# A change to a kernel

A Trainium2 kernel in Tile for eight cores. Each change is traced through the code before it is run; then its result is given, and at the end why.

## The inputs

From the reference program:

~~~python
D_MODEL = 2048
BATCH = 1
SEQ = 512
DEPTH = 1
D_MIX = D_MODEL
D_LRU = D_MIX // 2
D_RWKV = D_MIX - D_LRU
LRU_HEADS = 4
LRU_HEAD_DIM = D_LRU // LRU_HEADS
CONV_WIDTH = 4
LRU_C = 8.0
RWKV_HEAD_DIM = 64
RWKV_HEADS = D_RWKV // RWKV_HEAD_DIM
W_LORA = 64
A_LORA = 64
G_LORA = 160
RWKV_PROJ_W = 3 * D_RWKV + W_LORA + A_LORA + G_LORA
IN_W = 2 * D_LRU + RWKV_PROJ_W
D_FF = -(-8 * D_MODEL // (3 * 256)) * 256
N_MOD = 6
RMS_EPS = 1e-6
GN_EPS = 64e-5
L2_EPS = 1e-12
kernel_name = "hybrid_rglru_rwkv7_adaln_layer"
_IN_SPLITS = [D_LRU, 2 * D_LRU]
_RWKV_SPLITS = [int(s) for s in np.cumsum([D_RWKV, D_RWKV, D_RWKV, W_LORA, A_LORA])]
_first_inputs = setup_float32
~~~

The reference program's inputs, by name, type and shape, before any split over the cores:

~~~text
x: bfloat16 [1, 512, 2048]
c: bfloat16 [1, 2048]
w_ada: bfloat16 [1, 2048, 12288]
b_ada: bfloat16 [1, 12288]
norm_mix_g: bfloat16 [1, 2048]
w_in: bfloat16 [1, 2048, 5408]
conv_w: bfloat16 [1, 4, 1024]
conv_b: bfloat16 [1, 1024]
lru_wa: bfloat16 [1, 4, 256, 256]
lru_ba: bfloat16 [1, 1024]
lru_wx: bfloat16 [1, 4, 256, 256]
lru_bx: bfloat16 [1, 1024]
lru_lambda: bfloat16 [1, 1024]
rwkv_mu: bfloat16 [1, 3360]
rwkv_w0: bfloat16 [1, 1024]
rwkv_w2: bfloat16 [1, 64, 1024]
rwkv_a0: bfloat16 [1, 1024]
rwkv_a2: bfloat16 [1, 64, 1024]
rwkv_g2: bfloat16 [1, 160, 1024]
rwkv_k_k: bfloat16 [1, 1024]
rwkv_k_a: bfloat16 [1, 1024]
rwkv_r_k: bfloat16 [1, 16, 64]
rwkv_ln_g: bfloat16 [1, 1024]
rwkv_ln_b: bfloat16 [1, 1024]
w_out: bfloat16 [1, 2048, 2048]
norm_ffn_g: bfloat16 [1, 2048]
w_gu: bfloat16 [1, 2048, 11264]
w_down: bfloat16 [1, 5632, 2048]
final_norm_g: bfloat16 [2048]
~~~

## The kernel

This version passes the check below. Parts that the changes do not touch are left out, as marked.

~~~python
import concourse.bass as bass
from concourse import mybir
BF = mybir.dt.bfloat16
F32 = mybir.dt.float32
ACT = mybir.ActivationFunctionType
OP = mybir.AluOpType
AX = mybir.AxisListType
R8 = ("core_a", "core_b", "hbm")
GRP = [list(range(8))]
P = 128
T = 512
EXPM = -0.6065306597126334
# ... lines 13 to 26 left out
def bc(ap, shape):
    return ap.broadcast_to(shape)
def kernel(tc, ins, outs):
    nc = tc.nc
    v, s, g, pe, sy = nc.vector, nc.scalar, nc.gpsimd, nc.tensor, nc.sync
    ds = bass.ds
# ... lines 33 to 36 left out
    ):
# ... lines 38 to 41 left out
        def B(i, shape=None, dt=F32):
            cnt[0] += 1
            return psp.tile(shape or [P, 512], dt, name=f"b{i}_{cnt[0]}", offset=i * 2 * K)
        def L(shape, dt, name, off):
            return big.tile(shape, dt, name=name, offset=int(off * K))
        xnA = L([P, 8, 16, 64], BF, "xnA", 0)
# ... lines 48 to 51 left out
        xs = L([P, 16, 64], BF, "xs", 43)
        hT = L([P, 16, 514], BF, "hT", 48)
        wlo = L([P, 16, 288], BF, "wlo", 64.5)
        wk = L([P, 16, P], BF, "wk", 73.5)
        wr = L([P, 16, P], BF, "wr", 77.5)
        wv = L([P, 16, P], BF, "wv", 81.5)
        wlru = L([P, 16, P], BF, "wlru", 85.5)
        wgt = L([P, 16, P], BF, "wgt", 89.5)
        ya = L([P, 8, T], BF, "ya", 94)
        yb = L([P, 8, T], BF, "yb", 102)
        u_all = L([P, 8, T], BF, "u_all", 110)
        wout = L([P, 16, 256], BF, "wout", 118)
        lo_all = L([P, 3, 8, 64], BF, "lo_all", 126)
# ... lines 65 to 67 left out
        bdb = cst.tile([P, P], BF, name="bdb")
        cent = cst.tile([P, P], BF, name="cent")
# ... lines 70 to 80 left out
        pid = nc.partition_id()
# ... lines 82 to 85 left out
        def ld(dst, src, after=(), depth=3):
            i = sy.dma_start(out=dst, in_=src)
            for a_ in after:
                tc.add_manual_dep(raw(i), iname(a_), DEP, reason="order")
            if len(lds) >= depth:
                tc.add_manual_dep(raw(i), iname(lds[-depth]), DEP, reason="throttle")
            lds.append(i)
            return i
        def ldt(dst, src, **kw):
            return sy.dma_start(out=dst, in_=src)
        tokt = cst.tile([1, 16], F32, name="tokt")
        ntok = [0]
        def token():
            i = g.memset(tokt[:, ntok[0]:ntok[0] + 1], 0.0)
            ntok[0] += 1
            return i
# ... lines 102 to 107 left out
        wada = ins["w_ada"][0].rearrange("(p k) (m c) -> p k m c", k=16, m=6)
# ... lines 109 to 112 left out
        xin = ins["x"][0].rearrange("(a p) f -> p a f", p=P)
# ... lines 114 to 118 left out
        for i, n in enumerate(("rwkv_k_k", "rwkv_k_a", "rwkv_w0", "rwkv_a0")):
            g.dma_start(out=row2[6 + i:7 + i], in_=ins[n][0:1])
        g.dma_start(out=row2[10:14], in_=ins["conv_w"][0])
        win = ins["w_in"][0].rearrange("(k p) c -> p k c", p=P)
        def wload(w_, o_, after=(), n=2):
            e_ = 16 // n
            for q in range(n):
                ld(w_[:, q * e_:(q + 1) * e_], win[:, q * e_:(q + 1) * e_, ds(pid * P + o_, P)], after)
        w2p = cst.tile([P, P], BF, name="w2p")
        a2p = cst.tile([P, P], BF, name="a2p")
        g2a = cst.tile([P, P], BF, name="g2a")
        g2b = cst.tile([P, P], BF, name="g2b")
        row3 = cst.tile([7, P], BF, name="row3")
        wa_ = cst.tile([P, 2, P], BF, name="wa_")
        wx_ = cst.tile([P, 2, P], BF, name="wx_")
        xown = cst.tile([P, 4, 256], BF, name="xown")
        fgb = cst.tile([P, 256], BF, name="fgb")
        gfb = cst.tile([P, 256], BF, name="gfb_b")
        v.memset(w2p[64:128], 0.0)
        v.memset(a2p[0:64], 0.0)
        v.memset(g2b[0:96], 0.0)
        v.tensor_copy(idb[:], idf[:])
        v.tensor_scalar(nidb[:], idf[:], -1.0, None, OP.mult)
        v.memset(bdb[:], 0.0)
        v.memset(bdb[0:64, 0:64], 1.0)
        v.memset(bdb[64:128, 64:128], 1.0)
        v.tensor_scalar(bd64[:], bdb[:], 1.0 / 64, None, OP.mult)
        v.tensor_tensor(cent[:], idb[:], bd64[:], OP.subtract)
        mAK = cst.tile([P, 2, 64], BF, name="mAK")
        mAB = cst.tile([P, 2, 64], BF, name="mAB")
        mPN = cst.tile([P, 64], BF, name="mPN")
        id2 = cst.tile([P, 64], BF, name="id2")
        for a in range(2):
            h_ = slice(64 * a, 64 * a + 64)
            v.tensor_copy(mAK[h_], mk2[h_, :, h_])
            v.tensor_scalar(mAB[h_], mk2[h_, :, h_], -1.0, None, OP.mult)
            v.tensor_scalar(mPN[h_], mkn[h_, h_], -1.0, None, OP.mult)
            v.tensor_copy(id2[h_], idb[h_, h_])
# ... lines 157 to 159 left out
        v.memset(gne[:], 64e-5)
        v.memset(rme[:], 1e-6)
        nhf = cst.tile([P, 1], F32, name="nhf")
        v.memset(nhf[:], -0.5)
# ... lines 164 to 170 stand in the diff
            inc = cx.remote_dma_broadcast_einops(dst, src, remote_sem=sm, repeat=pat)
# ... lines 172 to 177 stand in the diff
        v.scalar_tensor_tensor(junk[:, 1152:2048], xo[:, 1152:2048], 1.0, xo[:, 1152:2048], OP.mult, OP.mult, accum_out=ssq[:, 1:2])
        v.tensor_tensor(rsx[:], ssq[:, 0:1], ssq[:, 1:2], OP.add)
        v.tensor_scalar(rsx[:], rsx[:], 1.0 / 2048, 1e-6, OP.mult, OP.add)
        g.tensor_tensor(rsx[:], rsx[:], nhf[0:64], OP.pow)
        v.tensor_scalar(xo[:], xo[:], rsx[:], None, OP.mult)
        pxt = B(0, [P, 16, 64], BF)
        for k in range(16):
# ... lines 185 to 191 stand in the diff
        pe.matmul(pr1[:, 12:16], lhsT=nrow[:], rhs=idb[0:4, 0:4], start=True, stop=True)
        col1 = cst.tile([P, 16], F32, name="col1")
        v.tensor_copy(col1[:], pr1[:, 0:16])
        bada = col1[:, 0:12].rearrange("p (t m) -> p m t", t=2)
        gmx, gfn = col1[:, 12:14], col1[:, 14:16]
        pa = B(7)
# ... lines 198 to 201 left out
                              start=k == 0, stop=k == 15)
        mod4 = cst.tile([P, 2, 2], F32, name="mod4")
        v.tensor_tensor(mod4[:], pa[:, 0:4].rearrange("p (m t) -> p m t", m=2), bada[:, 0:2], OP.add)
# ... lines 205 to 215 stand in the diff
            G_ = gsa[:, k // 2, 0, k % 2:k % 2 + 1]
            S_ = gsa[:, k // 2, 1, k % 2:k % 2 + 1]
            o_ = hT[:, k, 2:514].rearrange("p (r t) -> p r t", r=8)
            if k % 3 < 2:
                v.tensor_scalar(o_, xnA[:, :, k], G_, S_, OP.mult, OP.add)
            else:
                s.activation(o_, xnA[:, :, k], ACT.Identity, bias=S_, scale=G_)
        wa2 = L([P, 16, 4, 256], BF, "wa2", 0)
        rec_cm = tc.sbuf_pool(name="rec", bufs=1)
        rec = rec_cm.__enter__()
        def h1(n):
            return rec.tile([P, T], BF, tag="h1", bufs=10, name=n)
        def R_(shape, dt, n):
            return rec.tile(shape, dt, name=n)
        def l2(n):
            return rec.tile([P, T], F32, tag="l2", bufs=5, name=n)
        prf = cst.tile([P, 24], F32, name="prf")
        pr2 = B(6)
        pe.matmul(pr2[:, 0:14], lhsT=row2[:], rhs=idb[0:14, 0:14], start=True, stop=True)
        v.tensor_copy(prf[:, 0:14], pr2[:, 0:14])
        omu = cst.tile([P, 6], F32, name="omu")
        v.tensor_scalar(omu[:], prf[:, 0:6], -1.0, 1.0, OP.mult, OP.add)
        ka1 = cst.tile([P, 1], F32, name="ka1")
        v.tensor_scalar(ka1[:], prf[:, 7:8], -1.0, 1.0, OP.mult, OP.add)
        def pc(i):
            return prf[:, i:i + 1]
        MU, KK, KA, W0, A0, CW, CB, BA, BX, LAM, LNG, LNB, RKP = 0, 6, 7, 8, 9, 10, 14, 15, 16, 17, 18, 19, 20
# ... lines 243 to 250 stand in the diff
            v.scalar_tensor_tensor(out[:, 1:T], src[:, 0:T - 1], pc(MU + i), tmp[:, 1:T], OP.mult, OP.add)
        mixA = L([P, T], F32, "mixA", 35)
        mixB = L([P, T], F32, "mixB", 37)
        rn = L([P, T], F32, "rn", 39)
        sw = L([P, T], F32, "sw", 41)
        Gp = L([P, T], F32, "Gp", 43)
# ... lines 257 to 298 stand in the diff
        v.tensor_scalar(kkr[:], km[:], pc(KK), None, OP.mult)
# ... lines 300 to 318 stand in the diff
        s.activation(E3p[:, :, 1:65], Gp[:].rearrange("p (c t) -> p c t", t=64), ACT.Exp, scale=EXPM)
        s.activation(E2[:], Gp[:], ACT.Exp, scale=-EXPM)
# ... lines 321 to 412 stand in the diff
                    o_ = slice((h * 4 + j) * 64, (h * 4 + j) * 64 + 64)
                    for a in range(2):
                        pe.matmul(pPn[hsl[a], o_], lhsT=PT[hsl[a], h, j], rhs=PN[hsl[a], h, j], start=True, stop=True)
            if pPt is not None:
                for h in range(2):
                    for j in range(4):
                        o_ = slice((h * 4 + j) * 64, (h * 4 + j) * 64 + 64)
                        for a in range(2):
                            pe.matmul(pPt[hsl[a], o_], lhsT=PN[hsl[a], h, j], rhs=PT[hsl[a], h, j], start=True, stop=True)
            nPN = rot("PN")
            v.tensor_copy(nPN[:].rearrange("p h j t -> p (h j t)"), pPn[:])
            PN = nPN
            if pPt is not None:
                nPT = rot("PT")
                s.copy(nPT[:].rearrange("p h j t -> p (h j t)"), pPt[:])
                PT = nPT
            for h in range(2):
                for j in range(4):
                    o_ = slice((h * 4 + j) * 64, (h * 4 + j) * 64 + 64)
                    for a in range(2):
                        pe.matmul(pTT[hsl[a], o_], lhsT=PN[hsl[a], h, j], rhs=TTb[hsl[a], h, j], start=False, stop=True,
                                  skip_group_check=True)
# ... lines 435 to 476 stand in the diff
                for a in range(2):
                    pe.matmul(pX[hsl[a], j, h], lhsT=TTb[hsl[a], h, j], rhs=RA[hsl[a], j, h].rearrange("p w x -> p (w x)"),
                              start=True, stop=True)
# ... lines 480 to 492 stand in the diff
                    bk, kk_ = btok[hsl[a], j, hsl[h]], ktok[hsl[a], j, hsl[h]]
                    vv = vt[hsl[a], j, hsl[h]]
# ... lines 495 to 511 stand in the diff
        Sb = rec.tile([P, 64], BF, tag="Sb", bufs=8, name="Sb")
        v.tensor_copy(Sb[:], NDc[:, 0])
        DD = cst.tile([P, 8], F32, name="DD")
        v.tensor_tensor(DD[:, 0:7], eG[:, 0:7], eG[:, 1:8], OP.mult)
        def ft(n):
            return rec.tile([P, 64], F32, tag=n, bufs=2, name=n)
        qD = ft("qD")
# ... lines 519 to 525 stand in the diff
            Sbs.append(Sb)
            if c < 6:
                ee = ft("ee")
                v.scalar_tensor_tensor(ee[:], qD[:], eG[:, c + 1:c + 2], NDc[:, c + 1], OP.mult, OP.add)
            v.scalar_tensor_tensor(Sb[:], pS[:, 0:64], eG[:, c:c + 1], qD[:], OP.mult, OP.add)
# ... lines 531 to 541 stand in the diff
            for j in range(4):
# ... lines 543 to 551 stand in the diff
        fsc = cst.tile([P, 1], F32, name="fsc")
        def ystate(cs_):
            for c in cs_:
                a, j = c % 2, c // 2
                for h in range(2):
                    i_ = pe.matmul(pY[hsl[h], a, j * 64:j * 64 + 64], lhsT=Sbs[c][hsl[h]], rhs=RTc[hsl[h], c], start=False,
                                   stop=True, skip_group_check=True)
                    tc.add_manual_dep(raw(i_), iname(fence[0]), DEP, reason="row tiles share a bank")
        def gn(hf):
            hs = slice(hf * 256, hf * 256 + 256)
# ... lines 562 to 629 stand in the diff
            for t in range(2):
                for k in range(16):
                    pe.matmul(pm[:, m * 2 + t:m * 2 + t + 1], lhsT=wa2[:, k, m, t * P:(t + 1) * P], rhs=cs[:, k:k + 1],
                              start=k == 0, stop=k == 15)
        mod6 = cst.tile([P, 3, 2], F32, name="mod6")
        v.tensor_tensor(mod6[:], pm[:, 0:6].rearrange("p (m t) -> p m t", m=3), bada[:, 2:5], OP.add)
        shf = cst.tile([P, 2], BF, name="shf")
        v.tensor_copy(shf[:], mod6[:, 1])
        Gf = cst.tile([P, 2], F32, name="Gf")
        v.scalar_tensor_tensor(Gf[:], mod6[:, 2], 1.0, gfn, OP.add, OP.mult)
        bcast(cc, shfa[:], shf[:], "R p t -> S p R t", sem[4])
        bcast(cc, yb[:, :, 0:256], ybo[:, 0:256], "R p t -> S p R t", sem[6])
        gn(1)
        bcast(cc, yb[:, :, 256:512], ybo[:, 256:512], "R p t -> S p R t", sem[7])
        cc1.__exit__(None, None, None)
        wguA = L([P, 16, 4, P], BF, "wguA", 32)
        wguB = L([P, 16, 7, P], BF, "wguB", 64.5)
        guin = ins["w_gu"][0].rearrange("(k p) c -> p k c", p=P)
        def gload(dst, o_, n):
            for q in range(2):
                src = guin[:, 8 * q:8 * q + 8, ds(pid * 704 + o_, n)]
                ld(dst[:, 8 * q:8 * q + 8], src if n <= P else src.rearrange("p k (m c) -> p k m c", c=P))
# ... lines 652 to 660 left out
        ld(wa2[:, :, 3], wada[:, :, 5, ds(pid * 256, 256)])
# ... lines 662 to 664 left out
        x2T = L([P, 2, T], F32, "x2T", 110)
        zz = L([P, 2, T], BF, "zz", 114)
        sqz = L([P, 2, T], BF, "sqz", 116)
        rsb = L([P, T], F32, "rsb", 126)
        ssg = cst.tile([8, T], F32, name="ssg")
        ssl = cst.tile([1, T], F32, name="ssl")
# ... lines 671 to 683 stand in the diff
        v.tensor_copy(z_all[:, :, :, 1], shfa[:])
        toks = []
        for hf in range(2):
            hs = slice(hf * 256, hf * 256 + 256)
            for t in range(2):
                for k in range(8):
                    pe.matmul(po[t][:, hs], lhsT=wout[:, 8 + k, t * P:(t + 1) * P], rhs=yb[:, k, hs], start=False, stop=k == 7,
                              skip_group_check=True)
                v.scalar_tensor_tensor(x2T[:, t, hs], po[t][:, hs], mod6[:, 0, t:t + 1], xoT[:, t, hs], OP.mult, OP.add)
                s.activation(sqz[:, t, hs], x2T[:, t, hs], ACT.Square)
                v.tensor_scalar(zz[:, t, hs], x2T[:, t, hs], Gf[:, t:t + 1], None, OP.mult)
            bcast(cc, z_all[:, :, :, 2 + hf * 256:258 + hf * 256], zz[:, :, hs], "R p t s -> S p R t s", sem[hf])
            toks.append(token())
            pss = B(5)
            for t in range(2):
                pe.matmul(pss[:, 0:256], lhsT=onb[:], rhs=sqz[:, t, hs], start=t == 0, stop=t == 1)
# ... lines 700 to 706 stand in the diff
        v.tensor_tensor(gfc[:], pgf[:, 0:256], gfb[:], OP.add)
        wd = L([P, 8, 5, 256], BF, "wd", 0)
        wdh = L([P, 4, 256], BF, "wdh", 20)
        x2k = L([P, 4, 256], F32, "x2k", 22)
        wdin = ins["w_down"][0].rearrange("(r q) f -> r q f", r=8)
        wdp = wdin.rearrange("(a b) q f -> b q a f", b=2)
        for b in range(2):
            ld(wdh[64 * b:64 * b + 64], wdp[b, 640:704])
        for r in range(8):
            ld(wd[:, r], wdin[r, 0:640].rearrange("(i p) f -> p i f", p=P))
# ... lines 717 to 719 left out
        act_all = ffn.tile([P, 8, 5, T], BF, name="act_all")
        act_h = ffn.tile([P, 9, T], BF, name="act_h")
        ca = tc.collective(replica_groups=GRP, shared_outs=[act_all[:], act_h[:]], sems=2)
        cc = ca.__enter__()
        sem = list(cc.sems)
# ... lines 725 to 729 left out
        def rstd(h2):
            hs2 = slice(h2 * 256, h2 * 256 + 256)
            prs = B(h2)
            pe.matmul(prs[:, 0:256], lhsT=onf[0:8], rhs=ssg[0:8, hs2], start=True, stop=True)
            s.preload_act_table_set("natural_log_exp_and_others")
            s.activation(rsb[:, hs2], prs[:, 0:256], ACT.Ln, scale=1.0 / 2048, bias=rme[:])
            s.activation(rsb[:, hs2], rsb[:, hs2], ACT.Exp, scale=-0.5)
        def gu(m, hf, bk):
            p_ = B(bk)
            r_ = slice(1, 258) if hf == 0 else slice(258, 514)
            n = 257 if hf == 0 else 256
            for k in range(16):
                pe.matmul(p_[:, 0:n], lhsT=gw(m, k), rhs=z_all[:, k // 2, k % 2, r_], start=k == 0, stop=k == 15)
            if hf == 0:
                s.copy(shb[:, m:m + 1], p_[:, 0:1])
                return p_[:, 1:257]
            return p_[:, 0:256]
        for hf in range(2):
            hs = slice(hf * 256, hf * 256 + 256)
            inc = 0
            for i in range(6):
# ... lines 751 to 772 left out
                if i == 0:
# ... lines 774 to 777 left out
                    for b in range(2):
                        inc += cc.remote_dma_broadcast_einops(act_h[64 * b:64 * b + 64, 1 - b:9 - b, hs], ac[0:64],
                                                              remote_sem=sem[hf], repeat="R p t -> S p R t")
                else:
                    v.tensor_tensor(tu[:], up_, rsb[:, hs], OP.mult)
                    v.scalar_tensor_tensor(ac[:], tu[:], ub_, sg[:], OP.add, OP.mult)
                    inc += cc.remote_dma_broadcast_einops(act_all[:, :, i - 1, hs], ac[:], remote_sem=sem[hf],
                                                          repeat="R p t -> S p R t")
            cc.wait_inc(sem[hf], inc, acquire=[act_all[:, :, :, hs], act_h[:, :, hs]])
# ... lines 787 to 794 left out
        cf = tc.collective(replica_groups=GRP, shared_outs=[x3_all[:]], sems=4)
        cc = cf.__enter__()
        sem = list(cc.sems)
# ... lines 798 to 802 left out
        for q in range(4):
# ... lines 804 to 819 left out
            bcast(cc, x3_all[:, q], pay[:], "R p f -> S p R f", sem[q])
# ... lines 821 to 825 left out
            for b in range(2):
                bs = slice(4 * b, 4 * b + 4)
                src = x3_all[:, q, bs, 0:128].bitcast(BF)
# ... lines 829 to 836 left out
~~~

## The check

Each version is built for the chip and then run in the instruction-level simulator with its race detector on. The run must end, and the outputs must be finite and agree with the reference within bounds. A version can fail by a data race, a semaphore race, a deadlock, NaN or inf, wrong values, a read of memory that it has not written, or a refusal by the build. The simulator fills memory that was never written with NaN and refuses most reads of bytes that still belong to an earlier tile. Tile gives a tile its slot at its first write; tiles of one tag take their slots in the order in which the code first writes them, while other ready work may be reordered; a deadlock over slots is found when the kernel is built.

## Change 1, to the kernel above

~~~diff
--- before.py
+++ after.py
@@ -164,7 +164,7 @@
         gsa = cst.tile([P, 8, 2, 2], F32, name="gsa")
         shfa = cst.tile([P, 8, 2], BF, name="shfa")
         lo_s = cst.tile([P, 3, 64], BF, name="lo_s")
-        cc1 = tc.collective(replica_groups=GRP, shared_outs=[xnA[:], gsa[:], lo_all[:], u_all[:], ya[:], shfa[:], yb[:]], sems=8)
+        cc1 = tc.collective(replica_groups=GRP, shared_outs=[xnA[:], gsa[:], lo_all[:], u_all[:], ya[:], shfa[:], yb[:]], sems=9)
         cc = cc1.__enter__()
         sem = list(cc.sems)
         def bcast(cx, dst, src, pat, sm):
@@ -172,6 +172,7 @@
             cx.wait_inc(sm, inc, acquire=[dst])
         cs = cst.tile([P, 16], BF, name="cs")
         s.activation(cs[:], cT[:], ACT.Silu)
+        s.preload_act_table_set("sigmoid_and_others")
         ssq = cst.tile([64, 2], F32, name="ssq")
         rsx = cst.tile([64, 1], F32, name="rsx")
         s.activation(junk[:, 0:1152], xo[:, 0:1152], ACT.Square, accum_out=ssq[:, 0:1])
@@ -185,7 +186,7 @@
             pe.transpose(pxt[:, k], xo[:, k * P:(k + 1) * P], idb[0:64, 0:64])
         v.tensor_copy(xs[:, 0:8], pxt[:, 0:8])
         s.copy(xs[:, 8:16], pxt[:, 8:16])
-        bcast(cc, xnA[:], xs[:], "R p k t -> S p R k t", sem[5])
+        xinc = [cc.remote_dma_broadcast_einops(xnA[:, :, 0:8], xs[:, 0:8], remote_sem=sem[5], repeat="R p k t -> S p R k t")]
         pr1 = B(6)
         for t in range(2):
             pe.matmul(pr1[:, t * 6:t * 6 + 6], lhsT=brow[:, t * P:(t + 1) * P], rhs=idb[0:6, 0:6], start=True, stop=True)
@@ -205,11 +206,15 @@
         gs = cst.tile([P, 2, 2], F32, name="gs")
         v.scalar_tensor_tensor(gs[:, 0], mod4[:, 1], 1.0, gmx, OP.add, OP.mult)
         v.tensor_copy(gs[:, 1], mod4[:, 0])
-        bcast(cc, gsa[:], gs[:], "R p m t -> S p R m t", sem[0])
+        ginc = cc.remote_dma_broadcast_einops(gsa[:], gs[:], remote_sem=sem[0], repeat="R p m t -> S p R m t")
+        xinc.append(cc.remote_dma_broadcast_einops(xnA[:, :, 8:16], xs[:, 8:16], remote_sem=sem[8], repeat="R p k t -> S p R k t"))
         t0 = token()
-        wload(wk, 3072, (t0,))
+        cc.wait_inc(sem[5], xinc[0], acquire=[xnA[:, :, 0:8]])
+        cc.wait_inc(sem[0], ginc, acquire=[gsa[:]])
+        cc.wait_inc(sem[8], xinc[1], acquire=[xnA[:, :, 8:16]])
         for q in range(2):
-            ld(wlo[:, 8 * q:8 * q + 8], win[:, 8 * q:8 * q + 8, 5120:5408])
+            ld(wlo[:, 8 * q:8 * q + 8], win[:, 8 * q:8 * q + 8, 5120:5408], (t0,))
+        wload(wk, 3072)
         ldt(w2p[0:64], ins["rwkv_w2"][0])
         ldt(a2p[64:128], ins["rwkv_a2"][0], depth=4)
         for k in range(16):
@@ -243,8 +248,6 @@
         def proj(w_, p_, ks):
             for k in ks:
                 pe.matmul(p_[:], lhsT=w_[:, k], rhs=hT[:, k, 2:514], start=k == 0, stop=k == 15)
-        pk = B(1)
-        proj(wk, pk, range(16))
         def mix(src, i, out, tmp):
             s.activation(tmp[:], src[:], ACT.Identity, scale=omu[:, i:i + 1])
             v.tensor_copy(out[:, 0:1], tmp[:, 0:1])
@@ -257,42 +260,40 @@
         cm = L([P, T], BF, "cm", 45)
         v.memset(cm[:], 1.0)
         v.memset(cm[:].rearrange("p (c t) -> p c t", t=64)[:, :, 0:1], 0.0)
+        E3p = R_([P, 8, 66], BF, "E3p")
+        v.memset(E3p[:, :, 0:1], 1.0)
         v.tensor_copy(hown[:], hT[:, :, ds(pid * 64 + 1, 65)])
         plo = B(0)
+        plo3 = plo[:, 0:195].rearrange("p (i t) -> p i t", i=3)
         for i, o_ in enumerate((0, 128, 160)):
             for k in range(16):
                 pe.matmul(plo[:, i * 65:i * 65 + 65], lhsT=wlo[:, k, o_:o_ + P], rhs=hown[:, k], start=k == 0, stop=k == 15)
-        lm = cst.tile([P, 3, 64], F32, name="lm")
-        for i in range(3):
-            s.activation(lm[:, i], plo[:, i * 65 + 1:i * 65 + 65], ACT.Identity, scale=omu[:, 3 + i:4 + i])
-            v.scalar_tensor_tensor(lm[:, i], plo[:, i * 65:i * 65 + 64], pc(MU + 3 + i), lm[:, i], OP.mult, OP.add)
+        lm = L([P, 3, 64], F32, "lm", 37)
+        lm2 = L([P, 3, 64], F32, "lm2", 38)
+        v.tensor_tensor(lm[:], plo3[:, :, 1:65], bc(omu[:, 3:6].unsqueeze(2), [P, 3, 64]), OP.mult)
+        v.tensor_tensor(lm2[:], plo3[:, :, 0:64], bc(prf[:, 3:6].unsqueeze(2), [P, 3, 64]), OP.mult)
+        v.tensor_tensor(lm[:], lm[:], lm2[:], OP.add)
+        s.activation(lo_s[0:64, 0], lm[0:64, 0], ACT.Tanh)
         s.activation(lo_s[:, 1:3], lm[:, 1:3], ACT.Sigmoid)
-        s.activation(lo_s[0:64, 0], lm[0:64, 0], ACT.Tanh)
         v.tensor_copy(lo_s[64:128, 0], lm[64:128, 0])
         bcast(cc, lo_all[:], lo_s[:], "R p a t -> S p a R t", sem[1])
         t1k = token()
-        wload(wr, 2048)
+        pk = B(1)
+        proj(wk, pk, range(16))
+        for q in range(2):
+            ld(wv[:, 8 * q:8 * q + 8], win[:, 8 * q:8 * q + 8, ds(pid * P + 4096, P)], (t1k,) if q else ())
         ldt(g2a[:], ins["rwkv_g2"][0][0:128], depth=4)
         ldt(g2b[96:128], ins["rwkv_g2"][0][128:160], depth=5)
-        for q in range(2):
-            ld(wv[:, 8 * q:8 * q + 8], win[:, 8 * q:8 * q + 8, ds(pid * P + 4096, P)], (t1k,) if q else ())
         wload(wlru, 0)
         for i, n in enumerate(("conv_b", "lru_ba", "lru_bx", "lru_lambda")):
             ldt(row3[i:i + 1], ins[n][0:1], depth=4 + i)
-        wload(wgt, 1024)
         ldt(row3[4:5], ins["rwkv_ln_g"][0:1], depth=4)
         ldt(row3[5:6], ins["rwkv_ln_b"][0:1], depth=4)
         ldt(row3[6:7], ins["rwkv_r_k"][0].rearrange("h k -> (h k)").unsqueeze(0), depth=4)
+        wload(wr, 2048)
+        wload(wgt, 1024)
         ldt(wa_[:], ins["lru_wa"][0, 0].rearrange("(k p) c -> p k c", p=P), depth=4)
         ldt(wx_[:], ins["lru_wx"][0, 0].rearrange("(k p) c -> p k c", p=P), depth=4)
-        for q in range(2):
-            ld(wout[:, 8 * q:8 * q + 8], ins["w_out"][0].rearrange("(k p) c -> p k c", p=P)[:, 8 * q:8 * q + 8])
-        for m in range(3):
-            for q in range(2):
-                ld(wa2[:, 8 * q:8 * q + 8, m], wada[:, 8 * q:8 * q + 8, 2 + m, ds(pid * 256, 256)])
-        ld(xown[:], xin[:, :, ds(pid * 256, 256)])
-        ldt(fgb[:], ins["final_norm_g"].rearrange("(o f) -> o f", o=1).broadcast_to([P, 256]), depth=4)
-        ldt(gfb[:], ins["b_ada"][0:1, ds(pid * 256 + 5 * 2048, 256)].broadcast_to([P, 256]), depth=4)
         km = h1("km")
         mix(pk, 1, km, mixA)
         kkr = L([P, T], BF, "kkr", 46)
@@ -300,19 +301,17 @@
         sq = L([P, T], BF, "sq", 47)
         v.tensor_tensor(sq[:], kkr[:], kkr[:], OP.mult)
         lo_f = [lo_all[:, i].rearrange("p r t -> p (r t)") for i in range(3)]
-        E3p = R_([P, 8, 66], BF, "E3p")
-        v.memset(E3p[:, :, 0:1], 1.0)
         pw, pav = B(2), B(3)
         pe.matmul(pw[:], lhsT=w2p[:], rhs=lo_f[0], start=True, stop=True)
         pe.matmul(pav[:], lhsT=a2p[:], rhs=lo_f[0], start=True, stop=True)
         s.activation(sw[:], pw[:], ACT.Sigmoid, bias=pc(W0))
         av = h1("av")
         s.activation(av[:], pav[:], ACT.Sigmoid, bias=pc(A0))
+        s.preload_act_table_set("natural_log_exp_and_others")
         v.tensor_tensor_scan(Gp[:], cm[:], sw[:], 0.0, OP.mult, OP.add)
         psq = B(5)
         pe.matmul(psq[:], lhsT=bdb[:], rhs=sq[:], start=True, stop=True)
         v.tensor_scalar(rn[:], psq[:], 1e-24, None, OP.max)
-        s.preload_act_table_set("natural_log_exp_and_others")
         s.activation(rn[:], rn[:], ACT.Ln)
         s.activation(rn[:], rn[:], ACT.Exp, scale=-0.5)
         E2 = h1("E2")
@@ -321,92 +320,91 @@
         eG = R_([P, 8], F32, "eG")
         s.activation(eG[:], Gp[:].rearrange("p (c t) -> p c t", t=64)[:, :, 63], ACT.Exp, scale=EXPM)
         c8 = lambda t_: t_[:].rearrange("p (c t) -> p c t", t=64)
-        pr = B(4)
-        proj(wr, pr, range(16))
-        pg = B(6)
-        pe.matmul(pg[:], lhsT=g2a[:], rhs=lo_f[1], start=True, stop=False)
-        pe.matmul(pg[:], lhsT=g2b[:], rhs=lo_f[2], start=False, stop=True)
         al = h1("al")
         v.tensor_tensor(al[:], kkr[:], rn[:], OP.mult)
         ar = R_([P, 2, 8, 64], BF, "ar")
-        v.tensor_tensor(ar[:, 0], c8(al), E3p[:, :, 0:64], OP.mult)
         bh = h1("bh")
         v.tensor_tensor(bh[:], al[:], av[:], OP.mult)
+        v.tensor_tensor(ar[:, 0], c8(al), E3p[:, :, 0:64], OP.mult)
         v.tensor_tensor(bh[:], bh[:], E2[:], OP.mult)
-        rm = h1("rm")
-        mix(pr, 0, rm, mixB)
-        v.tensor_tensor(ar[:, 1], c8(rm), E3p[:, :, 1:65], OP.mult)
+        kp = h1("kp")
+        kh = h1("kh")
+        g.tensor_scalar(kp[:], av[:], pc(KA), ka1[:], OP.mult, OP.add)
+        g.tensor_tensor(kp[:], kp[:], km[:], OP.mult)
+        v.tensor_tensor(kh[:], kp[:], E2[:], OP.mult)
+        def low(n):
+            return tc.high_priority(offset=-n)
+        vm = R_([P, T], BF, "vm")
+        pv = B(4)
+        proj(wv, pv, range(16))
+        mix(pv, 2, vm, mixA)
+        pg = B(6)
         gT = R_([P, T], BF, "gT")
+        with low(100):
+            pe.matmul(pg[:], lhsT=g2a[:], rhs=lo_f[1], start=True, stop=False)
+            pe.matmul(pg[:], lhsT=g2b[:], rhs=lo_f[2], start=False, stop=True)
         s.copy(gT[:], pg[:])
-        AB = R_([P, 2, 4, 2, 64], BF, "AB")
-        AK = R_([P, 2, 4, 2, 64], BF, "AK")
+        AB1 = R_([P, 2, 4, 64], BF, "AB1")
+        AK = R_([P, 2, 2, 4, 64], BF, "AK")
         def rot(n):
             return rec.tile([P, 2, 4, 64], BF, tag=n, bufs=2, name=n)
         def tsl(c):
             return slice(c * 64, c * 64 + 64)
-        def low(n):
-            return tc.high_priority(offset=-n)
         hsl = [slice(0, 64), slice(64, 128)]
-        pAB = B(2, [P, 2, 4, 128])
-        pPN = B(0, [P, 2, 512])
-        PN = rot("PN")
-        for j in range(4):
-            for a in range(2):
-                c = 2 * j + a
-                for h in range(2):
-                    pe.matmul(pAB[hsl[a], h, j].rearrange("p (w t) -> p w t", w=2), lhsT=bh[hsl[h], tsl(c)], rhs=ar[hsl[h], :, c],
-                              start=True, stop=True)
-                    pe.matmul(pPN[hsl[a], h, j * 64:j * 64 + 64], lhsT=ar[hsl[h], 0, c], rhs=bh[hsl[h], tsl(c)], start=True, stop=True)
-        for h in range(2):
-            v.tensor_tensor(AB[:, h].rearrange("p j w t -> p j (w t)"), pAB[:, h],
-                            bc(mAB[:].rearrange("p w t -> p (w t)").unsqueeze(1), [P, 4, P]), OP.mult)
-        v.tensor_tensor(PN[:], pPN[:, :, 0:256].rearrange("p h (j t) -> p h j t", j=4),
-                        bc(mPN[:].unsqueeze(1).unsqueeze(1), [P, 2, 4, 64]), OP.mult)
+        m4 = lambda m_: bc(m_.unsqueeze(1).unsqueeze(1), [P, 2, 4, 64])
+        pp4 = lambda p_, w: p_[:, :, w * 256:w * 256 + 256].rearrange("p h (j t) -> p h j t", j=4)
+        pPP = B(2, [P, 2, 512])
+        PN, PT0 = rot("PN"), R_([P, 2, 4, 64], BF, "PT0")
+        def pair(dst, w, lf, rf):
+            for j in range(4):
+                for a in range(2):
+                    c = 2 * j + a
+                    for h in range(2):
+                        pe.matmul(dst[hsl[a], h, w * 256 + j * 64:w * 256 + j * 64 + 64], lhsT=lf(h, c), rhs=rf(h, c), start=True, stop=True)
+        f_al = lambda h, c: ar[hsl[h], 0, c]
+        f_rr = lambda h, c: ar[hsl[h], 1, c]
+        f_bh = lambda h, c: bh[hsl[h], tsl(c)]
+        f_kh = lambda h, c: kh[hsl[h], tsl(c)]
+        pair(pPP, 0, f_al, f_bh)
+        pair(pPP, 1, f_bh, f_al)
+        v.tensor_tensor(PN[:], pp4(pPP, 0), m4(mPN[:]), OP.mult)
+        v.tensor_tensor(PT0[:], pp4(pPP, 1), m4(mAB[:, 0]), OP.mult)
         TTb = rot("TTb")
-        v.tensor_tensor(TTb[:], AB[:, :, :, 0], bc(id2[:].unsqueeze(1).unsqueeze(1), [P, 2, 4, 64]), OP.add)
-        vm = R_([P, T], BF, "vm")
-        kp = h1("kp")
-        kh = h1("kh")
-        v.tensor_scalar(kp[:], av[:], pc(KA), ka1[:], OP.mult, OP.add)
-        v.tensor_tensor(kp[:], kp[:], km[:], OP.mult)
-        v.tensor_tensor(kh[:], kp[:], E2[:], OP.mult)
-        pAK = B(4, [P, 2, 4, 128])
-        for j in range(4):
-            for a in range(2):
-                c = 2 * j + a
-                for h in range(2):
-                    pe.matmul(pAK[hsl[a], h, j].rearrange("p (w t) -> p w t", w=2), lhsT=kh[hsl[h], tsl(c)], rhs=ar[hsl[h], :, c],
-                              start=True, stop=True)
-        plru, pv, pr3, pgt = B(7), B(1), B(6), B(6)
-        with low(300):
-            proj(wv, pv, range(16))
-        with low(350):
-            proj(wlru, plru, range(16))
+        v.tensor_tensor(TTb[:], PT0[:], m4(id2[:]), OP.add)
+        pAK0 = B(0, [P, 2, 512])
+        pair(pAK0, 0, f_kh, f_al)
+        plru, pr3, pgt, pr = B(7), B(5), B(5), B(6)
+        with low(100):
             pe.matmul(pr3[:, 0:7], lhsT=row3[:], rhs=idb[0:7, 0:7], start=True, stop=True)
             v.tensor_copy(prf[:, 14:21], pr3[:, 0:7])
             hb = cst.tile([P, 2], F32, name="hb")
             v.tensor_scalar(hb[:], prf[:, 15:17], 0.5, None, OP.mult)
-        with low(450):
+        with low(200):
+            proj(wlru, plru, range(16))
+        with low(350):
+            proj(wr, pr, range(16))
+        with low(500):
             proj(wgt, pgt, range(16))
         uf = l2("uf")
-        def conv0():
+        ub = h1("ub")
+        rk, rm, gl = h1("rk"), h1("rm"), R_([P, T], BF, "gl")
+        rkb = cst.tile([P, P], BF, name="rkb")
+        g.tensor_scalar(rkb[:], bdb[:], pc(RKP), None, OP.mult)
+        g.tensor_scalar(gl[:], gT[:], pc(LNG), 0.0, OP.mult, OP.add)
+        def conv():
             v.tensor_scalar(uf[:], plru[:], pc(CW + 3), pc(CB), OP.mult, OP.add)
-        def convk(k):
-            d = 3 - k
-            v.scalar_tensor_tensor(uf[:, d:T], plru[:, 0:T - d], pc(CW + k), uf[:, d:T], OP.mult, OP.add)
-        def mAKop(h):
-            v.tensor_tensor(AK[:, h].rearrange("p j w t -> p j (w t)"), pAK[:, h],
-                            bc(mAK[:].rearrange("p w t -> p (w t)").unsqueeze(1), [P, 4, P]), OP.mult)
+            for k in range(3):
+                d = 3 - k
+                v.scalar_tensor_tensor(uf[:, d:T], plru[:, 0:T - d], pc(CW + k), uf[:, d:T], OP.mult, OP.add)
         vt = R_([P, 4, P], BF, "vt")
         btok = R_([P, 4, P], BF, "btok")
         ktok = R_([P, 4, P], BF, "ktok")
         RA = R_([P, 4, 2, 2, 64], BF, "RA")
-        mix(pv, 2, vm, mixA)
         pTT = B(2, [P, 512])
         pe.matmul(pTT[:], lhsT=idb[:], rhs=TTb[:].rearrange("p h j t -> p (h j t)"), start=True, stop=True, skip_group_check=True)
-        PT = AB[:, :, :, 0]
+        PT = PT0
         for st in range(1, 6):
-            pPn = B(0)
+            pPn = B(4)
             pPt = B(3) if st < 5 else None
             for h in range(2):
                 for j in range(4):
@@ -435,42 +433,69 @@
             TTb = rot("TTb")
             s.copy(TTb[:].rearrange("p h j t -> p (h j t)"), pTT[:])
             if st == 1:
-                mAKop(0)
-                mAKop(1)
-                conv0()
-                for k in range(3):
-                    convk(k)
-                ub = h1("ub")
-                v.tensor_copy(ub[:], uf[:])
-                bcast(cc, u_all[:], ub[:], "R p t -> S p R t", sem[2])
-            if st == 2:
-                pbt = B(4)
+                v.tensor_tensor(AK[:, 0], pp4(pAK0, 0), m4(mAK[:, 0]), OP.mult)
+                pbt = B(0)
+                for j in range(4):
+                    pe.matmul(pbt[:, j * P:(j + 1) * P], lhsT=vm[:, j * P:(j + 1) * P], rhs=cent[:], start=True, stop=True)
+                s.copy(vt[:].rearrange("p j x -> p (j x)"), pbt[:])
+                pbt = B(1)
                 for j in range(4):
                     pe.matmul(pbt[:, j * P:(j + 1) * P], lhsT=ar[:, 0, 2 * j:2 * j + 2].rearrange("p c t -> p (c t)"), rhs=idb[:],
                               start=True, stop=True)
                 v.tensor_copy(RA[:, :, :, 0], pbt[:].rearrange("p (j h x) -> p j h x", j=4, h=2))
-                pbt = B(5)
+            if st == 2:
+                pbt = B(0)
                 for j in range(4):
                     pe.matmul(pbt[:, j * P:(j + 1) * P], lhsT=bh[:, j * P:(j + 1) * P], rhs=nidb[:], start=True, stop=True)
                 s.copy(btok[:].rearrange("p j x -> p (j x)"), pbt[:])
+                lt = cst.tile([P, 8], F32, name="lt")
+                v.tensor_scalar(lt[:, 0:1], pc(LAM), -1.0, pc(LAM), OP.mult, OP.max)
+                s.activation(lt[:, 1:2], lt[:, 0:1], ACT.Exp, scale=-1.0)
+                v.tensor_scalar(lt[:, 2:3], lt[:, 1:2], 1.0, None, OP.add)
+                s.activation(lt[:, 3:4], lt[:, 2:3], ACT.Ln)
+                v.tensor_scalar(lt[:, 4:5], lt[:, 2:3], -1.0, None, OP.add)
+                v.tensor_scalar(lt[:, 5:6], lt[:, 4:5], 0.0, None, OP.is_equal)
+                v.tensor_tensor(lt[:, 4:5], lt[:, 4:5], lt[:, 5:6], OP.add)
+                v.tensor_tensor(lt[:, 3:4], lt[:, 3:4], lt[:, 5:6], OP.add)
+                v.reciprocal(lt[:, 4:5], lt[:, 4:5])
+                v.tensor_tensor(lt[:, 3:4], lt[:, 3:4], lt[:, 4:5], OP.mult)
+                v.tensor_tensor(lt[:, 3:4], lt[:, 3:4], lt[:, 1:2], OP.mult)
+                v.tensor_scalar(lt[:, 6:7], pc(LAM), -1.0, 0.0, OP.mult, OP.max)
+                v.tensor_tensor(lt[:, 6:7], lt[:, 6:7], lt[:, 3:4], OP.add)
+                v.tensor_scalar(lt[:, 7:8], lt[:, 6:7], -8.0, None, OP.mult)
+                v.tensor_scalar(lt[:, 6:7], lt[:, 6:7], -4.0, None, OP.mult)
+                conv()
+                g.tensor_copy(ub[:], uf[:])
+                uinc = cc.remote_dma_broadcast_einops(u_all[:], ub[:], remote_sem=sem[2], repeat="R p t -> S p R t")
+                tu_ = token()
             if st == 3:
-                pbt = B(4)
+                pbt = B(0)
                 for j in range(4):
                     pe.matmul(pbt[:, j * P:(j + 1) * P], lhsT=kh[:, j * P:(j + 1) * P], rhs=idb[:], start=True, stop=True)
                 s.copy(ktok[:].rearrange("p j x -> p (j x)"), pbt[:])
+                pak = B(1)
+                for j in range(4):
+                    for h in range(2):
+                        o_ = slice((j * 2 + h) * 64, (j * 2 + h) * 64 + 64)
+                        for a in range(2):
+                            pe.matmul(pak[hsl[a], o_], lhsT=AK[hsl[a], 0, h, j], rhs=vt[hsl[a], j, h * 64:h * 64 + 64], start=True, stop=True)
+                v.tensor_copy(RA[:, :, :, 1], pak[:].rearrange("p (j h x) -> p j h x", j=4, h=2))
             if st == 4:
-                pvt = B(5)
-                for j in range(4):
-                    pe.matmul(pvt[:, j * P:(j + 1) * P], lhsT=vm[:, j * P:(j + 1) * P], rhs=cent[:], start=True, stop=True)
-                s.copy(vt[:].rearrange("p j x -> p (j x)"), pvt[:])
-        pak = B(1)
-        for j in range(4):
-            for h in range(2):
-                o_ = slice((j * 2 + h) * 64, (j * 2 + h) * 64 + 64)
-                for a in range(2):
-                    pe.matmul(pak[hsl[a], o_], lhsT=AK[hsl[a], h, j, 0], rhs=vt[hsl[a], j, h * 64:h * 64 + 64], start=True, stop=True)
-        v.tensor_copy(RA[:, :, :, 1], pak[:].rearrange("p (j h x) -> p j h x", j=4, h=2))
-        pX = B(4, [P, 4, 2, 128])
+                mix(pr, 0, rm, mixB)
+                v.tensor_tensor(ar[:, 1], c8(rm), E3p[:, :, 1:65], OP.mult)
+                g.tensor_tensor(rk[:], rm[:], kp[:], OP.mult)
+                cc.wait_inc(sem[2], uinc, acquire=[u_all[:]])
+                s.preload_act_table_set("gelu_apprx_tanh_and_others")
+        wo_in = ins["w_out"][0].rearrange("(k p) c -> p k c", p=P)
+        ld(wout[:, 0:8], wo_in[:, 0:8], (tu_,))
+        for m in range(3):
+            for q in range(2):
+                ld(wa2[:, 8 * q:8 * q + 8, m], wada[:, 8 * q:8 * q + 8, 2 + m, ds(pid * 256, 256)])
+        ld(xown[:], xin[:, :, ds(pid * 256, 256)])
+        ld(wout[:, 8:16], wo_in[:, 8:16])
+        ldt(fgb[:], ins["final_norm_g"].rearrange("(o f) -> o f", o=1).broadcast_to([P, 256]), depth=4)
+        ldt(gfb[:], ins["b_ada"][0:1, ds(pid * 256 + 5 * 2048, 256)].broadcast_to([P, 256]), depth=4)
+        pX = B(3, [P, 4, 2, 128])
         Xb = R_([P, 4, 2, 2, 64], BF, "Xb")
         for j in range(4):
             for h in range(2):
@@ -480,13 +505,14 @@
         for gi in range(2):
             (s.copy if gi == 0 else v.tensor_copy)(
                 Xb[:, 2 * gi:2 * gi + 2].rearrange("p j h w x -> p j h (w x)"), pX[:, 2 * gi:2 * gi + 2])
-        pMN = B(2, [P, 2, 2, 4, 64])
-        pRT = B(0, [P, 2, 512])
+        pP1 = B(6, [P, 2, 512])
+        pair(pP1, 0, f_bh, f_rr)
+        pair(pP1, 1, f_kh, f_rr)
+        pMN = B(0, [P, 2, 2, 4, 64])
         MT = R_([P, 4, 2, 64], BF, "MT")
         ND = R_([P, 4, 2, 64], F32, "ND")
         RT = R_([P, 4, 2, 64], BF, "RT")
         for j in range(4):
-            js = slice(j * 64, j * 64 + 64)
             for h in range(2):
                 for a in range(2):
                     W_, XV = Xb[hsl[a], j, h, 0], Xb[hsl[a], j, h, 1]
@@ -495,17 +521,10 @@
                     pe.matmul(pMN[hsl[h], a, 0, j], lhsT=W_, rhs=bk, start=True, stop=True)
                     pe.matmul(pMN[hsl[h], a, 1, j], lhsT=bk, rhs=XV, start=True, stop=False)
                     pe.matmul(pMN[hsl[h], a, 1, j], lhsT=kk_, rhs=vv, start=False, stop=True)
-        e4 = eG[:].rearrange("p (j a) -> p j a", a=2)
-        for a in range(2):
-            s.copy(MT[:, :, a], pMN[:, a, 0])
-            v.tensor_tensor(ND[:, :, a], pMN[:, a, 1], bc(e4[:, :, a].unsqueeze(2), [P, 4, 64]), OP.mult)
-        for j in range(4):
-            js = slice(j * 64, j * 64 + 64)
-            for h in range(2):
-                for a in range(2):
-                    pe.matmul(pRT[hsl[h], a, js], lhsT=Xb[hsl[a], j, h, 0], rhs=AB[hsl[a], h, j, 1], start=True, stop=True)
-        for a in range(2):
-            v.tensor_tensor(RT[:, :, a], pRT[:, a, 0:256].rearrange("p (j t) -> p j t", j=4), ar[:, 1, a::2], OP.add)
+        e4 = eG[:].rearrange("p (j a) -> p a j", a=2)
+        ja = lambda t_: t_[:].rearrange("p j a x -> p a j x")
+        s.copy(ja(MT), pMN[:, :, 0])
+        v.tensor_tensor(ja(ND), pMN[:, :, 1], bc(e4.unsqueeze(3), [P, 2, 4, 64]), OP.mult)
         NDc = ND[:].rearrange("p j a x -> p (j a) x")
         MTc = MT[:].rearrange("p j a x -> p (j a) x")
         RTc = RT[:].rearrange("p j a x -> p (j a) x")
@@ -519,7 +538,7 @@
         v.scalar_tensor_tensor(qD[:], NDc[:, 0], eG[:, 1:2], NDc[:, 1], OP.mult, OP.add)
         Sbs = [None, Sb]
         for c in range(1, 7):
-            pS = B(4 + c % 2)
+            pS = B(2 + c % 2)
             for h in range(2):
                 pe.matmul(pS[hsl[h], 0:64], lhsT=MTc[hsl[h], c], rhs=Sb[hsl[h]], start=True, stop=True)
             Sb = rec.tile([P, 64], BF, tag="Sb", bufs=8, name="Sb")
@@ -531,11 +550,20 @@
             if c < 6:
                 qD = ft("qD")
                 v.scalar_tensor_tensor(qD[:], pS[:, 0:64], DD[:, c:c + 1], ee[:], OP.mult, OP.add)
+            if c == 1:
+                v.tensor_tensor(AB1[:], pp4(pP1, 0), m4(mAB[:, 1]), OP.mult)
+                pRT = B(0, [P, 2, 512])
+                for j in range(4):
+                    for h in range(2):
+                        for a in range(2):
+                            pe.matmul(pRT[hsl[h], a, j * 64:j * 64 + 64], lhsT=Xb[hsl[a], j, h, 0], rhs=AB1[hsl[a], h, j], start=True, stop=True)
+                v.tensor_tensor(ja(RT), pRT[:, :, 0:256].rearrange("p a (j t) -> p a j t", j=4),
+                                ar[:, 1].rearrange("p (j a) t -> p a j t", a=2), OP.add)
+                v.tensor_tensor(AK[:, 1], pp4(pP1, 1), m4(mAK[:, 1]), OP.mult)
         ysq = h1("ysq")
         rs = R_([P, T], F32, "rs")
         t1 = R_([P, T], F32, "t1")
         ybo = R_([P, T], BF, "ybo")
-        gl = R_([P, T], BF, "gl")
         bvg = R_([P, T], F32, "bvg")
         pY = B(6, [P, 2, 512])
         def ylocal():
@@ -543,9 +571,9 @@
                 js = slice(j * 64, j * 64 + 64)
                 for h in range(2):
                     for a in range(2):
-                        pe.matmul(pY[hsl[h], a, js], lhsT=vt[hsl[a], j, hsl[h]], rhs=AK[hsl[a], h, j, 1],
+                        pe.matmul(pY[hsl[h], a, js], lhsT=vt[hsl[a], j, hsl[h]], rhs=AK[hsl[a], 1, h, j],
                                   start=j == 0, stop=False, skip_group_check=True)
-                        pe.matmul(pY[hsl[h], a, js], lhsT=Xb[hsl[a], j, h, 1], rhs=AB[hsl[a], h, j, 1],
+                        pe.matmul(pY[hsl[h], a, js], lhsT=Xb[hsl[a], j, h, 1], rhs=AB1[hsl[a], h, j],
                                   start=False, stop=False, skip_group_check=True)
             fence.append(v.tensor_copy(fsc[:], pY[:, 1, 255:256]))
         fence = []
@@ -562,68 +590,46 @@
             yv = pY[:, :, hf * 128:hf * 128 + 128].rearrange("p a (j t) -> p j a t", t=64)
             r4 = lambda t_: t_[:, hs].rearrange("p (j a t) -> p j a t", a=2, t=64)
             s.activation(r4(ysq), yv, ACT.Square)
-            pvr = B(2 + hf)
+            pvr = B(1 - hf)
             pe.matmul(pvr[:, 0:256], lhsT=bd64[:], rhs=ysq[:, hs], start=True, stop=True)
             v.tensor_tensor(r4(t1), yv, r4(gl), OP.mult)
             s.activation(rs[:, hs], pvr[:, 0:256], ACT.Ln, bias=gne[:])
             s.activation(rs[:, hs], rs[:, hs], ACT.Exp, scale=-0.5)
             v.tensor_tensor(t1[:, hs], t1[:, hs], rs[:, hs], OP.mult)
             v.tensor_tensor(ybo[:, hs], t1[:, hs], bvg[:, hs], OP.add)
-        lt = cst.tile([P, 8], F32, name="lt")
         up = R_([P, 2, T], BF, "up")
-        v.tensor_scalar(lt[:, 0:1], pc(LAM), -1.0, pc(LAM), OP.mult, OP.max)
-        s.activation(lt[:, 1:2], lt[:, 0:1], ACT.Exp, scale=-1.0)
-        v.tensor_scalar(lt[:, 2:3], lt[:, 1:2], 1.0, None, OP.add)
-        s.activation(lt[:, 3:4], lt[:, 2:3], ACT.Ln)
-        v.tensor_scalar(lt[:, 4:5], lt[:, 2:3], -1.0, None, OP.add)
-        v.tensor_scalar(lt[:, 5:6], lt[:, 4:5], 0.0, None, OP.is_equal)
-        v.tensor_tensor(lt[:, 4:5], lt[:, 4:5], lt[:, 5:6], OP.add)
-        v.tensor_tensor(lt[:, 3:4], lt[:, 3:4], lt[:, 5:6], OP.add)
-        v.reciprocal(lt[:, 4:5], lt[:, 4:5])
-        v.tensor_tensor(lt[:, 3:4], lt[:, 3:4], lt[:, 4:5], OP.mult)
-        v.tensor_tensor(lt[:, 3:4], lt[:, 3:4], lt[:, 1:2], OP.mult)
-        v.tensor_scalar(lt[:, 6:7], pc(LAM), -1.0, 0.0, OP.mult, OP.max)
-        v.tensor_tensor(lt[:, 6:7], lt[:, 6:7], lt[:, 3:4], OP.add)
-        v.tensor_scalar(lt[:, 7:8], lt[:, 6:7], -8.0, None, OP.mult)
-        v.tensor_scalar(lt[:, 6:7], lt[:, 6:7], -4.0, None, OP.mult)
+        v.tensor_copy(up[:], u_all[:, ds((pid // 2) * 2, 2)])
+        pgr, pgi = B(4), B(5)
+        for k in range(2):
+            pe.matmul(pgr[:], lhsT=wa_[:, k], rhs=up[:, k], start=k == 0, stop=k == 1)
+        ge = h1("ge")
+        rg, ig, aa, m2 = l2("rg"), l2("ig"), l2("aa"), l2("m2")
+        s.activation(rg[:], pgr[:], ACT.Tanh, bias=hb[:, 0:1], scale=0.5)
+        s.activation(ge[:], pgt[:], ACT.Gelu_apprx_tanh)
+        for k in range(2):
+            pe.matmul(pgi[:], lhsT=wx_[:, k], rhs=up[:, k], start=k == 0, stop=k == 1)
+        s.activation(ig[:], pgi[:], ACT.Tanh, bias=hb[:, 1:2], scale=0.5)
+        s.preload_act_table_set("natural_log_exp_and_others")
+        s.activation(m2[:], rg[:], ACT.Exp, scale=lt[:, 7:8], bias=lt[:, 7:8])
+        s.activation(aa[:], rg[:], ACT.Exp, scale=lt[:, 6:7], bias=lt[:, 6:7])
+        g.tensor_scalar(ig[:], ig[:], 1.0, 0.5, OP.add, OP.mult)
+        v.tensor_scalar(m2[:], m2[:], 1.0, -1e-38, OP.subtract, OP.min)
+        g.tensor_tensor(ig[:], ig[:], uf[:], OP.mult)
+        s.activation(m2[:], m2[:], ACT.Ln, scale=-1.0)
+        s.activation(m2[:], m2[:], ACT.Exp, scale=0.5)
         with low(100):
-            rk = h1("rk")
-            v.tensor_tensor(rk[:], rm[:], kp[:], OP.mult)
-            rkb = cst.tile([P, P], BF, name="rkb")
-            v.tensor_scalar(rkb[:], bdb[:], pc(RKP), None, OP.mult)
-            pbo = B(3)
+            pbo = B(0)
             pe.matmul(pbo[:], lhsT=rkb[:], rhs=rk[:], start=True, stop=True)
-            v.tensor_scalar(gl[:], gT[:], pc(LNG), None, OP.mult)
             v.tensor_tensor(bvg[:], pbo[:], vm[:], OP.mult)
             v.scalar_tensor_tensor(bvg[:], bvg[:], pc(LNB), gT[:], OP.add, OP.mult)
-        ge = h1("ge")
-        s.activation(ge[:], pgt[:], ACT.Gelu_apprx_tanh)
-        v.tensor_copy(up[:], u_all[:, ds((pid // 2) * 2, 2)])
-        pgr, pgi = B(0), B(1)
-        for k in range(2):
-            pe.matmul(pgr[:], lhsT=wa_[:, k], rhs=up[:, k], start=k == 0, stop=k == 1)
-        for k in range(2):
-            pe.matmul(pgi[:], lhsT=wx_[:, k], rhs=up[:, k], start=k == 0, stop=k == 1)
-        rg, ig, aa, m2 = l2("rg"), l2("ig"), l2("aa"), l2("m2")
-        s.activation(rg[:], pgr[:], ACT.Tanh, bias=hb[:, 0:1], scale=0.5)
-        s.activation(ig[:], pgi[:], ACT.Tanh, bias=hb[:, 1:2], scale=0.5)
-        s.preload_act_table_set("natural_log_exp_and_others")
-        s.activation(aa[:], rg[:], ACT.Exp, scale=lt[:, 6:7], bias=lt[:, 6:7])
-        s.activation(m2[:], rg[:], ACT.Exp, scale=lt[:, 7:8], bias=lt[:, 7:8])
-        v.scalar_tensor_tensor(ig[:], ig[:], 1.0, uf[:], OP.add, OP.mult)
-        v.tensor_scalar(m2[:], m2[:], -1.0, 1.0, OP.mult, OP.add)
-        v.tensor_scalar(m2[:], m2[:], 1e-38, None, OP.max)
-        s.activation(m2[:], m2[:], ACT.Ln)
-        s.activation(m2[:], m2[:], ACT.Exp, scale=0.5)
+        v.memset(m2[:, 0:1], 1.0)
+        v.tensor_tensor(ig[:], ig[:], m2[:], OP.mult)
+        v.tensor_tensor_scan(rg[:], aa[:], ig[:], 0.0, OP.mult, OP.add)
+        yao = R_([P, T], BF, "yao")
+        v.tensor_tensor(yao[:], rg[:], ge[:], OP.mult)
         ylocal()
         ystate(range(1, 4))
         gn(0)
-        v.memset(m2[:, 0:1], 1.0)
-        v.scalar_tensor_tensor(ig[:], ig[:], 0.5, m2[:], OP.mult, OP.mult)
-        v.tensor_tensor_scan(rg[:], aa[:], ig[:], 0.0, OP.mult, OP.add)
-        yao = R_([P, T], BF, "yao")
-        v.tensor_tensor(yao[:], rg[:], ge[:], OP.mult)
-        bcast(cc, ya[:], yao[:], "R p t -> S p R t", sem[3])
         ystate(range(4, 8))
         pm = B(2)
         for m in range(3):
@@ -671,13 +677,13 @@
         cz = tc.collective(replica_groups=GRP, shared_outs=[z_all[:, :, :, 2:514], ssg[:]], sems=4)
         cc = cz.__enter__()
         sem = list(cc.sems)
-        pxo = B(4, [P, 2, 512], BF)
+        pxo = B(5, [P, 2, 512], BF)
         for t in range(2):
             for q in range(4):
                 pe.transpose(pxo[:, t, q * P:(q + 1) * P], xown[:, q, t * P:(t + 1) * P], idb[:])
         xoT = rec.tile([P, 2, 512], BF, name="xoT")
         s.copy(xoT[:], pxo[:])
-        po = [B(0), B(1)]
+        po = [B(4), B(3)]
         for t in range(2):
             for k in range(8):
                 pe.matmul(po[t][:], lhsT=wout[:, k, t * P:(t + 1) * P], rhs=ya[:, k], start=k == 0, stop=False, skip_group_check=True)
@@ -700,7 +706,7 @@
             s.copy(ssl[0:1, hs], pss[0:1, 0:256])
             bcast(cc, ssg[0:8, hs], ssl[0:1, hs], "R p t -> S (R p) t", sem[2 + hf])
         cz.__exit__(None, None, None)
-        pgf = B(3)
+        pgf = B(2)
         for k in range(16):
             pe.matmul(pgf[:, 0:256], lhsT=bc(cs[:, k:k + 1], [P, P]), rhs=wa2[:, k, 3], start=k == 0, stop=k == 15)
         gfc = cst.tile([P, 256], F32, name="gfc")
~~~

### Trace

1. Hunks in order.
- Collective: `sems=8` becomes `sems=9`; a preload of `sigmoid_and_others` is added.
- The `xnA` broadcast splits into k 0:8 on `sem[5]` and 8:16 on `sem[8]`; `gsa` stays on `sem[0]`; the waits stand later and loads are reordered.
- `pk` projection moves after the `lo_s` broadcast; `E3p` is made earlier; `lm`, `lm2` go to 37K and 38K in `big`.
- Loads of `wv`, `wlru`, `wr`, `wgt`, `wout`, `wa2`, `xown` are reordered.
- `AB` and `AK` split by half; `pPP` uses banks 2-3, `pAK0` banks 0-1, `pv` bank 4, `pg` and `pr` bank 6, `pr3` and `pgt` bank 5.
- Squaring loop: `pPn` goes to bank 4, `lt` and `conv` move into st 2, and the `u_all` wait into st 4.
- `pX` banks 3-4, `pP1` 6-7, `pMN` and `pRT` 0-1, `pS` 2-3.
- The tail is rewritten: gates on banks 4 and 5, `pbo` 0, `pvr` 1-hf. The block holding `yao` and its broadcast changes.
- `pxo` goes to bank 5, `po` to 4 and 3, `pgf` to 2.

2. Do split semaphores mix increments? `xinc[0]` is raised on `sem[5]`, `ginc` on `sem[0]`, `xinc[1]` on `sem[8]`, and each has one `wait_inc` naming its own slice. The two slices join to k 0:16, so the `hT` loop reads `xnA[:, :, k]` for k=0, 7 and 15 all acquired. Index 8 exists with nine semaphores. Each semaphore has one sender group and one wait.

3. Are `lm` and `lm2` clear of neighbours? Each is 3*64*4 = 768 bytes, at 37K and 38K, inside `mixB` (37K to 39K). `mixB` is first written by `mix(pr, 0, rm, mixB)` at st 4, long after `v.tensor_copy(lo_s[64:128, 0], lm[64:128, 0])`. `mixA` at 35K ends at 37K. Operands: `plo3` is PSUM and the broadcast is SBUF, so each product has only one PSUM tensor input.

4. Does tag "h1" with 10 buffers close? First writes run km, av, E2, al, bh, kp, kh, ub (st 2), rm (st 4), rk (st 4): ten. `ge` is the eleventh and needs a slot that is free again; km's last reader is `g.tensor_tensor(kp[:], kp[:], km[:], OP.mult)`, far earlier. `ysq` is the twelfth and needs another, such as av's, whose readers are `bh` and `kp`. Tag "l2" holds uf, rg, ig, aa, m2: five of five. No cycle over slots.

5. Do row tiles share a bank? `pair` writes `dst[hsl[a], h, ...]` with `lhsT` on `hsl[h]`; dimension 1 is 512 fp32, one 2 KiB bank, so row tile h lands in bank h. At j=0, a=0: h=0 goes to bank 2 and h=1 to bank 3; at j=3, a=1 the same. `pMN[hsl[h], a, ...]` has row tile a in bank a (2*4*64 fp32 = 2 KiB). `pRT` likewise. `pak` and `pX` put row tile a on partitions a, so different row tiles of one bank take different quadrants, and the Trainium skill's PSUM page says different quadrants of one bank run clean. `pY` mixes row tiles a and h between its two phases, and the dependency on `fence[0]` separates them.

6. PSUM reuse: `pPn` in bank 4 follows `mix(pv, ...)`; `pr` in bank 6 follows `s.copy(gT[:], pg[:])`; `pP1` in banks 6-7 follows the read of `pr` at st 4 and of `plru` in `conv` at st 2. `pX` in banks 3-4 follows the last `pPn` and `pPt` copies. `pgi` in bank 5 is first written after `s.activation(ge[:], pgt[:], ...)`. `pRT` in bank 0 follows the `MT` and `ND` copies. `pss` in bank 5 follows `s.copy(xoT[:], pxo[:])`. Each is ordered because a tile's first write waits until the tiles written earlier on its bytes have had their last use.

7. Are the new GpSimd operands legal? That engine has no PSUM access. `kp`, `av`, `rk`, `rkb`, `gl`, `ub`, `ig`, `uf` and the `prf` columns are all SBUF. `gl` needs `pc(LNG)`, column 19, written by `v.tensor_copy(prf[:, 14:21], pr3[:, 0:7])` above it. `lt` uses column 18 from the same copy. `AK[:, 0]` is written at st 1 and read by `pak` at st 3; `AK[:, 1]` and `AB1` are written at c == 1, before `ylocal()`.

8. Does the arithmetic of the gate survive? `m2 - 1` is clamped to at most -1e-38, then Ln with scale -1 gives ln(1 - m2). `ig` becomes (ig + 1)*0.5*uf, then times m2, the same product as the removed lines.
The st 5 trip: `pPt` is None, so only `PN` is rotated; `pTT` accumulates as before. PT0 has shape [P, 2, 4, 64], so `PT[hsl[a], h, j]` indexes it as it did the sliced `AB`.

9. Which waits and sends went with the removed tail block? The removed lines include `bcast(cc, ya[:], yao[:], "R p t -> S p R t", sem[3])`. The added lines end in `v.tensor_tensor(yao[:], rg[:], ge[:], OP.mult)`, followed directly by `ylocal()`, `ystate(range(1, 4))`, `gn(0)`, `ystate(range(4, 8))` and `pm = B(2)`. Nothing sends `yao`. The hunk's new side counts to exactly 46 lines, as its header says, so no line was lost there.

10. Is `ya` filled elsewhere? The later sends inside `cc1` are `shfa` on `sem[4]` and the two halves of `yb` on `sem[6]` and `sem[7]`. The first is `u_all` on `sem[2]`, then `lo_all` on `sem[1]`. No use of `sem[3]` of `cc1` remains, and no line writes `ya`. Lines left out are unchanged from a version where the send of `ya` was the removed line. Naming `ya[:]` in `shared_outs` declares a destination and moves no data.

11. Who reads `ya`? `pe.matmul(po[t][:], lhsT=wout[:, k, t * P:(t + 1) * P], rhs=ya[:, k], start=k == 0, ...)` for t=0,1 and k=0..7 reads all 8*512 bf16 of it, from 94K to 102K. At t=0, k=0 the moving operand is already bytes that no instruction wrote under that name. They are either NaN fill or bytes of an earlier tile at that offset; which one depends on left-out tiles of `big`. The later `yb` accumulation lands on top, so the outcome cannot be repaired downstream.

12. Weighing: the semaphore, slot and bank questions closed. The fault left is the read of `ya`, certain on every core and every schedule, since its only writer was dropped. The likely first symptom is a refused read of unwritten or stale bytes at the `po` matmuls; NaN carried through `po` into the outputs is the second reading. The forecast is a failure by an unwritten read.

Verdict before the run: it reads memory that it has not written, or goes out of bounds (chance of passing: 3 in 100).

### Result

The version read memory that it had not written, or went out of bounds.

~~~text
concourse.bass_interp.WorkerFailure: Worker process crashed during simulation: 1 (exit code 1), 3 (exit code 1), 4 (exit code 1), 6 (exit code 1), 7 (exit code 1)
Worker 1 raised RuntimeError: Attempt to read data for sbuf tensor ya_118 (id: 19) accessed memory that's uninitialized
(The other workers' errors are in this exception's `raised`, and on stderr.)
~~~

## Trying a fix

Steps 9 to 11 found it: the send of `yao` on `sem[3]` went with the tail block, so `ya` has no writer. The message's `ya_118` is that tile, refused on workers 1, 3, 4, 6 and 7; its printed reader is the `po` matmul with `rhs=ya[:, k]`.

~~~diff
--- before.py
+++ after.py
@@ -628,4 +628,5 @@
         yao = R_([P, T], BF, "yao")
         v.tensor_tensor(yao[:], rg[:], ge[:], OP.mult)
+        bcast(cc, ya[:], yao[:], "R p t -> S p R t", sem[3])
         ylocal()
         ystate(range(1, 4))
~~~

The restored push fills all eight slots of `ya` before the `po` matmuls, whose read waits for the count. `sem[3]` is unused elsewhere in `cc1` and the index exists among nine. `yao` is written just above and keeps its own slot. The remaining risk is a second fault hidden by the crash: reordered loads, the changed banks of the tail, or a race on a buffer reused late. The other steps of the trace closed those questions, so passing is likely. Chance of passing: 85 in 100.

The patched version passed the check.

The pass confirms that the missing send was the fault and that nothing behind it fails this check; the patched version was not run on a chip. The patch cures it with one line, giving up no printed part of the change. The first text's "refused on workers 1, 3, 4, 6 and 7" claims too much: those workers crashed, but only worker 1's error is printed. Its "The other steps of the trace closed those questions" claims too much as well: step 1 lists the reordered loads, and no step weighs them. The printed code shows no other place to mend.

## Why change 1 failed

The rule comes from the check: a version can fail by a read of memory that it has not written. An entry in `shared_outs` writes none. Before the change, the broadcast wrote these bytes, and `acquire=[dst]` in `bcast` made this core's later reads wait for the count.

A chip's result would be harmed too: the matmul would take whatever lies in those SBUF bytes in place of `yao` from the eight cores, and `po` would be wrong.

The trace in hindsight. The forecast was right, by the true cause; steps 9 to 11 decided it.

Step 5 is false in "different quadrants of one bank run clean" for row tiles: the PSUM page measured that for two different engines, and for TensorE quotes "different row tiles are not able to access the same PSUM bank at the same time".

Step 7 is false in "column 19" for `pc(LNG)` and in "`lt` uses column 18": the list gives LNG 18 and LAM 17. The copy of columns 14:21 covers both.

Step 8's "only `PN` is rotated" holds only of the pair `PN` and `PT`: `TTb = rot("TTb")` runs on that trip too.

Step 10 is false in "The first is `u_all`": `lo_all` is sent before it, and `xnA` and `gsa` earlier still. Step 10 also leaned on left-out lines.

The result settles step 11's doubt: the bytes are uninitialized.

To carry over. When a reordered block drops a broadcast, check that every buffer it filled still has a send or another writer before its first reader; an entry in `shared_outs` writes nothing.
